# A change to a kernel

A Trainium2 kernel in raw Bass. Each change is traced through the code before it is run; then its result is given, and at the end why.

## The inputs

From the reference program:

~~~python
D_MODEL = 1024
BATCH = 1
SEQ = 256
DEPTH = 4
N_MIXERS = 3
ROPE_THETA = 500000.0
EPS = 1e-6
Q_BLOCK = 128
MASK_VALUE = -1e30
A_HEADS = 8
A_HEAD_DIM = D_MODEL // A_HEADS // 2
A_V_DIM = 2 * A_HEAD_DIM
A_ROT = A_HEAD_DIM // 4
B_HEADS = 16
B_Q_RANK = 384
B_KV_RANK = 256
B_NOPE = 64
B_ROPE = 32
B_V = 64
C_GROUPS = ((128, 1), (512, 4), (2048, 16))
C_HEADS = 16
C_HEAD_DIM = 64
C_ROT = C_HEAD_DIM // 4
C_BLOCK = 64
FFN_DIM = -(-8 * D_MODEL // (3 * 256)) * 256
N_A = (DEPTH + 2) // 3
N_B = (DEPTH + 1) // 3
N_C = DEPTH // 3
DEPTH_2 = 2
POOL_GROUPS = 4
POOL_GROUP_DIM = 64
POOL_WINDOWS = (2, 4, 8, 16)
D_POOL = POOL_GROUPS * POOL_GROUP_DIM
D_CONV = 256
CONV_WIDTH = 31
N_HEADS = 8
N_KV_HEADS = 2
HEAD_DIM = 64
D_ATTN = N_HEADS * HEAD_DIM
D_KV = N_KV_HEADS * HEAD_DIM
IDX_HEADS = 8
IDX_DIM = 64
TOPK_MAX = 256
ROPE_THETA_2 = 10000.0
N_BRANCH = 3
D_IN = sum(IN_SIZES)
D_FF = 2816
FFN_CONV_WIDTH = 3
LN_EPS = 1e-5
DEEPNORM_ALPHA = (2 * DEPTH_2) ** 0.25
def setup_inputs(seed=0):
    out = dict(first_inputs(seed))
    for name, value in second_inputs(seed + 1).items():
        if name != "x":
            out[name + "_2"] = value
    return out
def setup_inputs(seed=0):
    import zlib
    import numpy as np
    out = dict(_drawn_inputs(seed))
    spreads = {}
    factors = {'final_norm': 2.731,
     'a_subln': 2.762,
     'b_q_norm': 8.0,
     'b_kv_norm': 7.553,
     'b_in_2': 5.649,
     'conv_dw_b_2': 8.0,
     'conv_ln_g_2': 8.0,
     'conv_ln_b_2': 21.382,
     'ffn_dw_b_2': 6.285,
     'pool_scale_2': 4.004}
    for name, (base, spread) in spreads.items():
        noise = np.random.default_rng([zlib.crc32(name.encode()), seed]).standard_normal(out[name].shape)
        drawn = base * np.exp(spread * noise) if base else spread * noise
        out[name] = jnp.asarray(drawn.astype(out[name].dtype))
    for name, factor in factors.items():
        out[name] = (out[name] * factor).astype(out[name].dtype)
    return out
~~~

## The kernel

This version passes the check below. Parts that the changes do not touch are left out, as marked.

~~~python
import math
from contextlib import ExitStack
import numpy as np
import concourse.bass as bass
from concourse import mybir
F32 = mybir.dt.float32
F32R = mybir.dt.float32r
I32 = mybir.dt.int32
ALU = mybir.AluOpType
ACT = mybir.ActivationFunctionType
AX = mybir.AxisListType
P = 128
T = 256
NT = T // P
D = 1024
KT = D // P
FFN = 2816
FT = FFN // P
DEPTH, DEPTH_2 = 4, 2
EPS, LN_EPS = 1e-6, 1e-5
ALPHA = (2 * DEPTH_2) ** 0.25
A_HEADS = 8
B_HEADS, B_QR, B_KVR, B_NOPE, B_ROPE, B_V = 16, 384, 256, 64, 32, 64
C_HEADS, C_GROUPS = 16, 3
HD = 64
N_HEADS, N_KV, IDX_HEADS, TOPK = 8, 2, 8, 64
CONV_W, FCW = 31, 3
FF_2 = 2816
POOL_WINDOWS = (2, 4, 8, 16)
FILL, TAKEN, NEG = -3.0e38, float(np.float32(-3.3e38)), -1.0e30
ROTATED_BEFORE_C = 16
SLOTS = 3
UNIT = 2048
BANKS = 8
ROWS = [("attn_norm", 32), ("ffn_norm", 32), ("final_norm", 8), ("a_subln", 2), ("b_q_norm", 3),
# ... lines 36 to 39 left out
Z_POOL, Z_CONV, Z_Q, Z_K, Z_V, Z_QI, Z_KI, Z_WI, Z_GATE = 0, 256, 768, 1280, 1408, 1536, 2048, 2112, 2120
B_ROWS = ([(Z_POOL + P * i, P) for i in range(10)] + [(Z_K, HD), (Z_K + HD, HD)]
          + [(Z_QI + P * i, P) for i in range(4)] + [(Z_KI, HD)] + [(Z_GATE + P * i, P) for i in range(24)])
B_POOL, B_CONV, B_Q, B_K, B_QI, B_KI, B_GATE = 0, 2, 6, 10, 12, 16, 17
def row_starts():
    at, n = {}, 0
    for name, rows in ROWS:
        at[name] = n
        n += rows
    for l in range(DEPTH_2):
        at["b_in", l] = n
        n += len(B_ROWS)
    return at, n
ROW, N_ROWS = row_starts()
ROW_TILES = -(-N_ROWS // P)
class Item:
    def __init__(self, bank, free):
        self.bank, self.free, self.done, self.step_done, self.step_free = bank, free, 0, 0, 0
class Unit:
    def __init__(self, index, loads, span=0, step_done=0):
        self.index, self.loads, self.slot = index, loads, index % SLOTS
        self.span, self.done, self.step_done = span, 0, step_done
    def at(self, i):
        u = Unit(self.index + i * self.span, self.loads)
        u.done = self.done + i * self.step_done
        return u
def build(nc, t, stages=99):
    with ExitStack() as ctx:
        def sb(name, shape, dt=F32, where=None):
            return (where or ctx).enter_context(nc.sbuf_tensor(name, shape, dt))
        def sem(name):
            return ctx.enter_context(nc.semaphore(name))
# ... lines 72 to 81 left out
        tab = sb("tab", [P, 6, T])
        rotm = sb("rotm", [P, 3, P])
# ... lines 84 to 86 left out
        brow = sb("brow", [1, DEPTH_2, 136])
# ... lines 88 to 98 left out
        invf = sb("invf", [P, 1])
# ... lines 100 to 102 left out
        banks = [ctx.enter_context(nc.psum_tensor(f"bank{b}", [P, 512], F32)) for b in range(BANKS)]
        with ExitStack() as area:
            Q = sb("Q", [P, 6144], where=area)
            K = sb("K", [P, 6144], where=area)
            V = sb("V", [P, 6144], where=area)
# ... lines 108 to 110 left out
        with ExitStack() as area:
            G = sb("G", [P, 24 * T], where=area)
            Y = sb("Y", [P, 12 * T], where=area)
# ... lines 114 to 116 left out
            Z = sb("Z", [P, 4352], where=area)
# ... lines 118 to 139 left out
        lamv = K[:, 0:512].rearrange("p (v d) -> p v d", d=HD)
# ... lines 141 to 145 left out
        PADW = 32
# ... lines 147 to 167 left out
        consts_landed = sem("consts_landed")
        consts2_landed = sem("consts2_landed")
        cmask_landed = sem("cmask_landed")
        lam_landed = sem("lam_landed")
# ... lines 172 to 242 left out
        def row_loads(part):
            out = []
            def add(at, src, c0=0, c1=P):
                n, done = src.shape[0], 0
                while done < n:
                    r = at + done
                    m = min(n - done, P - r % P)
                    dst = prow1 if r < P else prow2[:, r // P - 1, :]
                    if (r >= P) == part:
                        out.append((dst[r % P:r % P + m, c0:c1], src[done:done + m, :]))
                    done += m
            for name, rows in ROWS:
                a = t[name]
                if len(a.shape) == 1:
                    a = a.rearrange("(r n) -> r n", n=P)
                elif len(a.shape) == 2:
                    a = a.rearrange("l (r n) -> (l r) n", n=P)
                else:
                    a = a.rearrange("l c (r n) -> (l c r) n", n=P)
                add(ROW[name], a)
            for l in range(DEPTH_2):
                b, at = t["b_in_2"][l], ROW["b_in", l]
                for first, n, col in ((B_POOL, 10, Z_POOL), (B_QI, 4, Z_QI), (B_GATE, 24, Z_GATE)):
                    add(at + first, b[col:col + n * P].rearrange("(r n) -> r n", n=P))
                add(at + B_K, b[Z_K:Z_K + 2 * HD].rearrange("(r n) -> r n", n=P))
                for half in range(2):
                    k0 = Z_K + HD * (1 - half)
                    add(at + B_K + 1, b[k0:k0 + HD].rearrange("(r n) -> r n", n=HD), HD * half, HD * half + HD)
                    add(at + B_KI, b[Z_KI:Z_KI + HD].rearrange("(r n) -> r n", n=HD), HD * half, HD * half + HD)
            return out
        def rows_of(name, l):
            w = t[name] if l is None else t[name][l]
            return w.rearrange("(k p) n -> p k n", p=P)
        def view(width):
            return lambda slot: slot[:, 0:UNIT // width * width].rearrange("p (k n) -> p k n", n=width)
        def block_loads(name, l, n0, width=256, at=0, k=KT):
            w = rows_of(name, l)
            cols = slice(n0, n0 + width) if isinstance(n0, int) else bass.ds(n0, width)
            return [(lambda s, a=a: view(UNIT // k)(s)[:, a:a + k // 2, at:at + width], w[:, a:a + k // 2, cols])
                    for a in (0, k // 2)]
        def deep_loads(name, l, k0, n0=0):
            w = rows_of(name, l)
            return [(lambda s, j=j: view(1024)(s)[:, j, :],
                     w[:, k0 + j, n0:n0 + 1024] if isinstance(k0, int)
                     else w[:, bass.ds(k0 + j, 1), n0:n0 + 1024].rearrange("p k n -> p (k n)")) for j in range(2)]
        def gate_loads(name, l, n0):
            w = rows_of(name, l)
            out = []
            for z in range(2):
                cols = slice(n0 + z * FFN, n0 + z * FFN + P) if isinstance(n0, int) else bass.ds(n0 + z * FFN, P)
                out.append((lambda s, z=z: view(256)(s)[:, :, z * P:(z + 1) * P], w[:, :, cols]))
            return out
        def by_class(x, natural):
            if len(x.shape) == 3:
                return x.rearrange("p m (u c) -> p m c u" if natural else "p m (c u) -> p m c u", c=4)
            return x.rearrange("p (u c) -> p c u" if natural else "p (c u) -> p c u", c=4)
# ... lines 299 to 301 left out
        def _(pe):
# ... lines 303 to 305 left out
            def count(s, n=1):
                tally[s.name] = tally.get(s.name, 0) + n
                return tally[s.name]
            def open_item(bank, released=True):
                if uses[bank]:
                    pe.wait_ge(bank_free[bank], uses[bank])
                uses[bank] += released
                return Item(bank, uses[bank])
            def close(ins, *what):
                n_done[0] += 1
                ins.then_inc(pe_done, 1)
                for w in what:
                    w.done = n_done[0]
            def next_unit(loads):
                u = Unit(total[0], loads)
                total[0] += 1
                units.append(u)
                pe.wait_ge(lo_ready, u.index + 1)
                return u
            def loop_units(loads, n, rounds, per):
                for j in range(n):
                    u = Unit(total[0] + j, lambda r, j=j: loads(r, j), span=n, step_done=per)
                    u.rounds = rounds
                    units.append(u)
                    yield u
            def parts(u, width):
                return view(width)(w_hi[u.slot]), view(width)(w_lo[u.slot])
            def product(out, a, b, first, last):
                for n, (x, y) in enumerate(((a[0], b[0]), (a[0], b[1]), (a[1], b[0]))):
                    mm = nc.tensor.matmul(out, x, y, start=(first and n == 0), stop=(last and n == 2),
                                          skip_group_check=True)
                return mm
            def tiles(outs, w, cols, src, k=KT, gate=None):
                for j in range(k):
                    if gate is not None:
                        pe.wait_ge(h_ready, gate + j + 1)
                    s = [x[:, j, :] for x in src]
                    for m, (o, c) in enumerate(zip(outs, cols)):
                        mm = product(o, [x[:, j, c:c + P] for x in w], s, j == 0 and m == 0, j == k - 1)
                return mm
            def halves(bank):
                return [banks[bank][:, 0:T], banks[bank][:, T:2 * T]]
            def token_major(out, w, cols, tt, k=KT, k0=0, last=True):
                for j in range(k):
                    mm = product(out, [x[:, k0 + j, tt * P:(tt + 1) * P] for x in h], [x[:, j, cols] for x in w],
                                 j == 0, last and j == k - 1)
                return mm
            h = (h_hi, h_lo)
            def stats(bank, col, src, ts):
                for tt in range(NT):
                    for n, j in enumerate(ts):
                        mm = nc.tensor.matmul(banks[bank][:, col + tt:col + tt + 1], src[:, j, tt * P:(tt + 1) * P],
                                              ones[:, 0:1], start=(n == 0), stop=(n == len(ts) - 1))
                return mm
            def spread(bank, at, col):
                for tt in range(NT):
                    mm = nc.tensor.matmul(banks[bank][:, at + tt * P:at + (tt + 1) * P],
                                          rs[:, col + tt:col + tt + 1].to_broadcast([P, P]), ident[:],
                                          start=True, stop=True)
                return mm
# ... lines 366 to 385 left out
            def rows2():
                pe.wait_ge(rows2_landed, 16 * len(row_loads(1)))
                out = []
                for j in range(0, ROW_TILES - 1, 4):
                    r = open_item(j // 4)
                    for jj in range(j, min(j + 4, ROW_TILES - 1)):
                        n = min(P, N_ROWS - (jj + 1) * P)
                        mm = nc.tensor.transpose(banks[r.bank][:, (jj - j) * P:(jj - j) * P + n], prow2[0:n, jj, :],
                                                 ident[0:n, 0:n])
                    close(mm, r)
                    out.append(r)
                items["rows2"] = out
            norm = [None]
            def norm_sums():
                if norm[0]:
                    pe.wait_ge(squares_ready, count(squares_ready, 4))
                    s = open_item(6)
                    close(stats(6, 0, sq, range(KT)), s)
                    items[norm[0]] = [s]
            def norm_spread():
                if norm[0]:
                    pe.wait_ge(rs_ready, count(rs_ready))
                    b = open_item(7)
                    close(spread(7, 0, 0), b)
                    items[norm[0]].append(b)
                    norm[0] = None
            def sums(bank, src, ready):
                x = open_item(bank)
                for j in range(KT):
                    if j % 2 == 0:
                        ready(j // 2)
                    mm = nc.tensor.matmul(banks[bank][:, 0:T], ones[:], src[:, j, :], start=(j == 0), stop=(j == KT - 1))
                close(mm, x)
                return x
            def final():
                x = sums(6, sq, lambda j: pe.wait_ge(squares_ready, count(squares_ready)))
                items["final"] = [x]
            def rotation(r, x, m, n=2 * T, lo=0, hi=P, i=None):
                pe.wait_ge(bank_free[x.bank], x.free if i is None else i * x.step_free + x.free)
                close(nc.tensor.matmul(banks[r.bank][lo:hi, 0:n], rotm[lo:hi, m, lo:hi],
                                       pre[x.pre][lo:hi, 0:n], start=True, stop=True), r)
            def deep(name, l, n_units, src, tag, bank0, ready, looped=False):
# ... lines 428 to 477 left out
            def wo(name, l, tag, bank0, src_items=None):
                base = None if src_items else count(h_ready, 4) - 4
                def ready(n, i):
                    if src_items:
                        x = src_items[n]
                        pe.wait_ge(bank_free[x.bank], x.free)
                    else:
                        pe.wait_ge(h_ready, base + n + 1)
                flat = [x[:].rearrange("p m n -> p (m n)") for x in h]
                deep(name, l, 4, flat, tag, bank0, ready)
# ... lines 488 to 518 left out
                def ready(n, i):
                    pe.wait_ge(hidden_ready, hid0 + 2 * n + 2 if i is None else i * 6 + (hid0 + 2 * n + 2))
                deep(name_down, l, 11, (hid_hi, hid_lo), (tag, "down"), 0, ready, looped=True)
            def transposes(hd, plan, expos):
                pe.wait_ge(probs_ready, count(probs_ready))
                out = []
                for g, moves in enumerate(plan):
                    it = open_item(4 + (hd * len(plan) + g) % 2)
                    for a, b in moves:
                        mm = nc.tensor.transpose(banks[it.bank][:, b:b + P], expos[hd % 3][:, a:a + P], ident[:])
                    close(mm, it)
                    out.append(it)
                return out
            plain = [[(T * tt + kt * P, kt * T + tt * P) for kt in range(2) for tt in range(NT)]]
            def attn_a(i):
# ... lines 534 to 563 left out
                S, TT, O = [], [], []
# ... lines 565 to 605 left out
            def attn_64(tag, heads, score_parts, pv_parts, plan, v_of, masked=True):
                S, TT, O = [], [], []
# ... lines 608 to 637 left out
            def attn_b(i):
# ... lines 639 to 668 left out
                for q in range(4):
# ... lines 670 to 672 left out
                    for m in range(2):
# ... lines 674 to 676 left out
                        for hh in range(2):
                            col = (2 * m + hh) * 96
                            for j in range(3):
                                mm = product(banks[x.bank][0:96, hh * T:(hh + 1) * T], [y[:, j, col:col + 96] for y in w],
                                             [y[:, j, :] for y in h], j == 0, j == 2)
                        close(mm, x, *([u] if m else []))
# ... lines 683 to 689 left out
                for half in range(2):
                    u = next_unit(deep_loads("b_w_kvb", 0, 0, half * 1024))
                    w = parts(u, 1024)
                    for m in range(4):
                        x = open_item(5 + m % 2)
                        for hh in range(2):
                            col = (2 * m + hh) * P
                            for j in range(2):
                                mm = product(halves(x.bank)[hh], [y[:, j, col:col + P] for y in w],
                                             [y[:, 3 + j, :] for y in h], j == 0, j == 1)
                        close(mm, x)
# ... lines 701 to 740 left out
                    def take(bank):
                        pe.wait_ge(bank_free[bank], g * shares[bank] + (uses0[bank] + seen[bank]))
                        seen[bank] += 1
                        x = Item(bank, uses0[bank] + seen[bank])
                        x.step_done, x.step_free = per, shares[bank]
                        return x
# ... lines 747 to 776 left out
                def scores(hd):
                    a = HD * (hd % 2)
                    out = []
                    for tt in range(NT):
                        q0, q1 = tt * P, (tt + 1) * P
                        out.append([(0, T, qT[a:a + HD, hd // 2, q0:q1], kT[a:a + HD, hd // 2, :])]
                                   + [(g * P + P, g * P + 2 * P, qT[a:a + HD, 8 * g + hd // 2, q0:q1],
                                       kT[a:a + HD, 8 * g + hd // 2, q0:q1]) for g in (1, 2)])
                    return out
# ... lines 786 to 788 left out
            def ln(tag, source):
                at = 0 if source and source[0].bank else 4
                if source:
                    m = sums(at, xT, lambda j: pe.wait_ge(bank_free[source[j].bank], source[j].free))
                else:
                    m = sums(at, xT, lambda j: pe.wait_ge(y_ready, 2 * j + 2))
                v = sums(at + 1, sq, lambda j: pe.wait_ge(squares_ready, count(squares_ready)))
                count(ln_ready, KT)
                items[tag] = m, v
            def mix(l):
                gate = count(h_ready, KT) - KT
                it, us = {}, []
                def pair(loads, bank, first=False, cols=(0, P)):
                    u = next_unit(loads)
                    x = open_item(bank)
                    close(tiles(halves(bank)[:len(cols)], parts(u, 256), cols, h, gate=gate if first else None), x, u)
                    us.append(u)
                    return x
                wz = rows_of("w_in_2", l)
                def twice(col, width):
                    return [(lambda s, z=z: view(256)(s)[:, :, width * z:width * (z + 1)], wz[:, :, col:col + width])
                            for z in range(2)]
                it["pool"] = pair(block_loads("w_in_2", l, Z_POOL), 0, first=True)
# ... lines 812 to 817 left out
                for n, (loads, cols) in enumerate(plan):
# ... lines 819 to 821 left out
                    if n:
                        r = open_item(4 + (n - 1) % 2)
                        rotation(r, xs[n - 1], 2, n=T if n == 1 else 2 * T)
                        rr.append(r)
                u = next_unit([(lambda s: view(256)(s)[:, :, 0:P], wz[:, :, Z_V:Z_V + P]),
                               (lambda s: view(256)(s)[:, :, P:P + 8], wz[:, :, Z_WI:Z_WI + 8])])
                v = open_item(2)
                for tt in range(NT):
                    o = banks[2][:, tt * 136:(tt + 1) * 136]
                    token_major(o, parts(u, 256), slice(0, 136), tt, last=False)
                    mm = nc.tensor.matmul(o, ones[0:1, :], brow[0:1, l, :], start=False, stop=True, skip_group_check=True)
                close(mm, v, u)
                us.append(u)
# ... lines 835 to 896 left out
                def flat(*xs):
                    return [x[:].rearrange("p m n -> p (m n)") for x in xs]
# ... lines 899 to 902 left out
                O = items[tag, "O"]
# ... lines 904 to 927 left out
                elif kind == "rms":
                    norm[0] = arg
                elif kind == "A":
                    attn_a(arg)
                elif kind == "B":
                    attn_b(arg)
                elif kind == "C":
                    attn_c(arg)
                elif kind == "ffn":
                    ffn("f_w_gu", "f_w_out", arg, ("ffn", arg))
                    last_add[0] = (("ffn", arg), "down")
                elif kind == "rows2":
                    rows2()
                elif kind == "final":
                    final()
                elif kind in ("ln", "ln_last"):
                    ln(arg, None if arg[0] == "ln_in_g_2" else items[last_add[0]])
                elif kind == "mix":
                    mix(arg)
                    last_add[0] = (("m", arg), "wo")
                elif kind == "ffn2":
                    ffn("w_up_2", "w_down_2", arg, ("ffn2", arg))
                    last_add[0] = (("ffn2", arg), "down")
                elif kind == "end":
                    end()
        @block.sync
        def _(sp):
            sp.dma_start(xrows, t["x"][0].rearrange("(t p) n -> p t n", p=P)).then_inc(x_landed, 16)
            def load(u, loads):
                for dst, src in loads:
                    sp.dma_start(dst(raw[u.slot]), src).then_inc(landed[u.slot], 16)
            n = 0
            while n < len(units):
                u = units[n]
                if n == 1:
                    sp.wait_ge(rows_landed, 16 * len(row_loads(0)))
                if not u.span:
                    if u.index >= SLOTS:
                        sp.wait_ge(lo_ready, u.index + 1 - SLOTS)
                    load(u, u.loads)
                    n += 1
                    continue
                body = units[n:n + u.span]
                first, last = u.rounds
                with sp.Fori(first, last) as i:
                    for b in body:
                        sp.wait_ge(lo_ready, i * b.span + (b.index + 1 - SLOTS))
                        load(b, b.loads(i))
                n += len(body)
            out = t["out"][0].rearrange("(t p) n -> p t n", p=P)
            for g in range(2):
                for x in items["end"][2 * g:2 * g + 2]:
                    sp.wait_ge(bank_free[x.bank], x.free)
                sp.dma_start(out[:, :, 512 * g:512 * (g + 1)], xrows[:, :, 512 * g:512 * (g + 1)]).then_inc(out_stored, 16)
            sp.wait_ge(out_stored, 32)
        @block.gpsimd
        def _(pool):
            gp = nc.gpsimd
            gp.memset(ones[:], 1.0).then_inc(ident_ready, 1)
            gp.memset(ident[:], 0.0).then_inc(ident_ready, 1)
            pool.wait_ge(ident_ready, 2)
            gp.affine_select(out=ident[:], in_=ident[:], compare_op=ALU.not_equal, fill=1.0, base=0,
                             pattern=[[-1, P]], channel_multiplier=1).then_inc(ident_ready, 1)
            for n in range(3):
                gp.memset(idle[:, n:n + 1], 0.0).then_inc(hidden_ready, 1)
            seen_m, seen_b, tiles_before = 0, 0, 0
            def split_hidden():
                def step(j, at, n, i=None):
                    k = tiles_before + n + 1
                    pool.wait_ge(product_ready, k if i is None else i * 3 + k)
                    gp.tensor_copy(hid_hi[:, at], hT[:, j, :]).then_inc(hid_step, 1)
                    pool.wait_ge(hid_step, k if i is None else i * 3 + k)
                    gp.tensor_tensor(hid_lo[:, at], hT[:, j, :], hid_hi[:, at].bitcast(F32),
                                     ALU.subtract).then_inc(hidden_ready, 1)
# ... lines 1002 to 1007 left out
            for kind, arg in phases():
                if kind == "B":
                    seen_b += 1
                    pool.wait_ge(kr_ready, seen_b)
                    gp.tensor_copy(kT[64:96, 0:B_HEADS, :],
                                   kr[64:96, :].unsqueeze(1).to_broadcast([32, B_HEADS, T])).then_inc(kr_spread, 1)
                if kind == "second":
                    pool.wait_ge(area_free, 1)
                    gp.memset(poolw[:], 0.0).then_inc(poolw_zeroed, 1)
# ... lines 1017 to 1057 left out
        def _(act):
            tally = {}
            fn = nc.scalar.activation
            def count(s, n=1):
                tally[s.name] = tally.get(s.name, 0) + n
                return tally[s.name]
            def done(x, i=None):
                act.wait_ge(pe_done, x.done if i is None else i * x.step_done + x.done)
            def freed(x):
                act.wait_ge(bank_free[x.bank], x.free)
            def free(ins, x):
                ins.then_inc(bank_free[x.bank], 1)
            def round_unit(slot, nth, i=None, step=0):
                act.wait_ge(landed[slot], 32 * nth if i is None else i * (32 * step) + 32 * nth)
                nc.scalar.copy(w_hi[slot][:], raw[slot][:]).then_inc(hi_ready, 1)
            def refill(u, i=None):
                if i is None and u.index + SLOTS >= total[0]:
                    return
                done(u, i)
                round_unit(u.slot, u.index // SLOTS + 2, i, u.span // SLOTS)
            late = []
            def refills(tag, hold=False):
                head, loop, tail = items[tag, "units"]
                if hold:
                    late.append((tail or head)[-1])
                    head, tail = (head, tail[:-1]) if tail else (head[:-1], tail)
                for u in head:
                    refill(u)
                if loop and loop[-1].at(2).index + SLOTS < total[0]:
                    with act.Fori(1, 3) as i:
                        for u in loop:
                            refill(u, i)
                elif loop:
                    for u in [u.at(i) for i in (1, 2) for u in loop]:
                        refill(u)
                for u in tail:
                    refill(u)
            for dst, src in row_loads(0):
                act.dma_start(dst, src).then_inc(rows_landed, 16)
            round_unit(0, 1)
            for dst, name in ((tab, "c_tab"), (rotm, "c_rotm"), (invf, "c_invf")):
                act.dma_start(dst[:], t[name]).then_inc(consts_landed, 16)
            for n, name in enumerate(("a_lambda_q1", "a_lambda_k1", "a_lambda_q2", "a_lambda_k2")):
                for l in range(2):
                    act.dma_start(lamv[:, 2 * n + l, :], t[name][l:l + 1, :].to_broadcast([P, HD])).then_inc(lam_landed, 16)
            for (a, b, col) in ((0, P, Z_V), (P, P + 8, Z_WI)):
                act.dma_start(brow[0:1, :, a:b], t["b_in_2"][:, col:col + b - a].unsqueeze(0)).then_inc(consts_landed, 16)
            def second():
                act.wait_ge(angles_ready, 2)
                fn(tabd[:, 1, :], red, ACT.Sin)
                fn(tabd[:, 0, :], scr, ACT.Sin, scale=-1.0, bias=eps[:, 2:3]).then_inc(sines_ready, 1)
            def rms(source, at, ordered):
                freed(items["start"][1])
                for j, x in enumerate(source):
                    freed(x)
                    for k in (2 * j, 2 * j + 1):
                        fn(ordered(h_hi[:, k, :], False), ordered(xT[:, k, :], True), ACT.Identity,
                           scale=pcol[:, at + k:at + k + 1], bias=eps[:, 3:4]).then_inc(hi_part, 1)
                for j in range(4):
                    s = slice(2 * j, 2 * j + 2)
                    fn(ordered(sq[:, s, :], False), ordered(xT[:, s, :], True), ACT.Square).then_inc(squares_ready, 1)
                if late:
                    refill(late.pop())
                else:
                    round_unit(1, 1)
                    round_unit(2, 1)
            def norm_deviation():
                deviation(items[norm[0]][0], ((0, 2, D),))
            def whole_deviation(x, n, e, out):
                done(x)
                free(fn(out, banks[x.bank][:, 0:T], ACT.Sqrt, scale=1.0 / n, bias=eps[:, e:e + 1]), x)
            def deviation(s, spans, e=0):
                done(s)
                for a, b, n in spans:
                    ins = fn(std[:, a:b], banks[s.bank][:, a:b], ACT.Sqrt, scale=1.0 / n, bias=eps[:, e:e + 1])
                free(ins, s)
            norm = [None]
            def round_parts(n, width, scaled=None):
                for k in range(n):
                    if scaled:
                        freed(scaled[k])
                    else:
                        act.wait_ge(to_split, count(to_split))
                    s = slice(width * k, width * (k + 1))
                    nc.scalar.copy(h_hi[:, s, :], hT[:, s, :]).then_inc(hi_part, 1)
            def pair_of(x):
                return banks[x.bank][:].rearrange("p (m n) -> p m n", m=2)
            def attn_a(i):
# ... lines 1146 to 1165 left out
                S, TT, O = items[i, "S"], items[i, "T"], items[i, "O"]
# ... lines 1167 to 1189 left out
            def probs_t(hd, TT):
                if hd >= 2:
                    act.wait_ge(pe_done, TT[hd - 2][-1].used)
                for g, it in enumerate(TT[hd]):
                    done(it)
                    free(nc.scalar.copy(expoT[hd % 2][:, 512 * g:512 * (g + 1)], banks[it.bank][:]), it)
            def attn_64(tag, heads, masked, dst=None, natural=lambda x: x):
                S, TT, O = items[tag, "S"], items[tag, "T"], items[tag, "O"]
# ... lines 1198 to 1219 left out
            def like(b, out):
                return b if len(out.shape) == 3 else b.rearrange("p m (c u) -> p m c u", c=4)
# ... lines 1222 to 1257 left out
            def attn_c(i):
# ... lines 1259 to 1277 left out
                act.dma_start(cmask, t["c_cmask"]).then_inc(cmask_landed, 16)
                act.dma_start(pos_i, t["positions_2"].to_broadcast([P, T])).then_inc(pos_landed, 16)
                attn_64(i, C_HEADS, True, natural=lambda x: x.rearrange("p m (u c) -> p m c u", c=4))
                refills((i, "wo"), True)
            def ffn(tag, before):
                head, body, tail = items[tag, "up"]
                def step(j, n, u, x, i=None):
                    refill(u, i)
                    act.wait_ge(bank_free[x.bank], x.free if i is None else i + x.free)
                    fn(pre[j][:, 0:T], pre[j][:, 0:T], ACT.Silu).then_inc(gate_ready, 1)
# ... lines 1288 to 1308 left out
                def offset(dst, k):
                    act.wait_ge(ln_ready, ready + k + 1)
                    return fn(dst[:, k, :], hT[:, k, :], ACT.Identity, bias=pcol[:, at + k:at + k + 1])
# ... lines 1312 to 1318 left out
            def mix(l):
# ... lines 1320 to 1322 left out
                def offset(dst, x, row, tiles=2, func=ACT.Identity):
                    done(x)
                    for m in range(tiles):
                        ins = fn(dst(m), banks[x.bank][:, m * T:(m + 1) * T], func, bias=pcol[:, b0 + row + m:b0 + row + m + 1])
                    free(ins, x)
                    refill(next(us))
# ... lines 1329 to 1346 left out
                with act.Fori(0, 4) as i:
                    for n, (u, x) in enumerate(it["gates"]):
                        done(x, i)
                        for m in range(2):
                            ins = fn(gates[:, bass.ds(i * 6 + (2 * n + m), 1), :], banks[x.bank][:, m * T:(m + 1) * T].unsqueeze(1),
                                     ACT.Sigmoid, bias=pcol[:, bass.ds(i * 6 + (b0 + B_GATE + 2 * n + m), 1)])
                        free(ins, x)
# ... lines 1354 to 1372 left out
            def ffn2(tag, l, before):
                head, body, tail = items[tag, "up"]
                w, b = ROW["ffn_dw_w_2"] + l * FCW * 44 + 2 * 44, ROW["ffn_dw_b_2"] + l * 44
                def step(n, j, u, x, i=None):
                    def col(at):
                        return pcol[:, at:at + 1] if i is None else pcol[:, bass.ds(i * 3 + at, 1)]
                    k = before + n + 1
                    act.wait_ge(hidden_ready, k if i is None else i * 3 + k)
                    done(x, i)
                    for m, tile in ((0, 0), (1, 22)):
                        ins = fn(pre[j][:, m * T:(m + 1) * T], banks[x.bank][:, m * T:(m + 1) * T], ACT.Identity,
                                 scale=col(w + tile + n), bias=col(b + tile + n))
                    ins.then_inc(taps_started, 1)
                    refill(u, i)
# ... lines 1387 to 1398 left out
            for kind, arg in phases():
                if kind == "lambda":
                    act.wait_ge(lam_sums, 1)
                    fn(lame[:], lams[:], ACT.Exp).then_inc(lam_exps, 1)
                elif kind == "second":
                    second()
                elif kind == "rms":
                    c = arg[1] == "attn_norm" and arg[0] % 3 == 2
# ... lines 1407 to 1429 left out
        def _(dve):
# ... lines 1431 to 1434 left out
            def count(s, n=1):
                tally[s.name] = tally.get(s.name, 0) + n
                return tally[s.name]
            def done(x, i=None):
                dve.wait_ge(pe_done, x.done if i is None else i * x.step_done + x.done)
            def freed(x, i=None):
                dve.wait_ge(bank_free[x.bank], x.free if i is None else i * x.step_free + x.free)
            def free(ins, x):
                ins.then_inc(bank_free[x.bank], 1)
            def link(ins, behind=0):
                steps[0] += 1
                ins.then_inc(dve_step, 1)
                if steps[0] > behind:
                    dve.wait_ge(dve_step, steps[0] - behind)
            def rest(slot, nth, i=None, step=0):
                dve.wait_ge(hi_ready, nth if i is None else i * step + nth)
                v_.tensor_tensor(w_lo[slot][:], raw[slot][:], w_hi[slot][:].bitcast(F32), ALU.subtract).then_inc(lo_ready, 1)
            def refill(u, i=None):
                if i is None and u.index + SLOTS >= total[0]:
                    return
                rest(u.slot, u.index + SLOTS + 1, i, u.span)
# ... lines 1456 to 1467 left out
                elif loop:
                    for u in [u.at(i) for i in (1, 2) for u in loop]:
                        refill(u)
                for u in tail:
                    refill(u)
            def start():
                v_.memset(eps[:, 0:1], EPS)
                v_.memset(eps[:, 1:2], LN_EPS)
                v_.memset(eps[:, 3:4], 0.0)
                link(v_.memset(eps[:, 2:3], math.pi / 2))
                xs, r = items["start"]
                for j, x in enumerate(xs):
                    done(x)
                    free(v_.tensor_copy(xT[:, 2 * j:2 * j + 2, :], banks[x.bank][:].rearrange("p (m n) -> p m n", m=2)), x)
                done(r)
                free(v_.tensor_copy(pcol[:, 0:P], banks[r.bank][:, 0:P]), r)
                freed(r)
                for b in (5, 6):
                    x = items["idle", b]
                    done(x)
                    free(v_.tensor_copy(rot[b - 5][:, 0:P], banks[b][:, 0:P]), x)
                rest(0, 1)
            def lambdas():
                dve.wait_ge(lam_landed, 16 * 8)
                for n in range(2):
                    ins = v_.tensor_tensor(lamp[:, 2 * n:2 * n + 2, :], lamv[:, 4 * n:4 * n + 2, :],
                                           lamv[:, 4 * n + 2:4 * n + 4, :], ALU.mult)
                link(ins)
                v_.tensor_reduce(lams[:], lamp[:], AX.X, ALU.add).then_inc(lam_sums, 1)
                dve.wait_ge(lam_exps, 1)
                link(v_.tensor_tensor(neglam[:], lame[:, 2:4], lame[:, 0:2], ALU.subtract))
                for l in range(2):
                    v_.tensor_scalar(neglam[:, l:l + 1], neglam[:, l:l + 1], -lambda_init(3 * l), None, ALU.add)
                    ins = v_.tensor_scalar(subg[:, l:l + 1], pcol[:, ROW["a_subln"] + l:ROW["a_subln"] + l + 1],
                                           1.0 - lambda_init(3 * l), None, ALU.mult)
                link(ins)
                dve.wait_ge(consts_landed, 16 * 5)
            def second():
                dve.wait_ge(pos_landed, 16)
                v_.tensor_copy(ang, pos_i).then_inc(area_free, 1)
                dve.wait_ge(area_free, 1)
                link(v_.tensor_scalar(ang, ang, invf[:, 0:1], None, ALU.mult))
                link(v_.tensor_scalar(turns, ang, 1.0 / (2 * math.pi), MAGIC, ALU.mult, ALU.add))
                link(v_.tensor_scalar(turns, turns, -MAGIC, None, ALU.add))
                for part in TWO_PI:
                    link(v_.scalar_tensor_tensor(ang, turns, -part, ang, ALU.mult, ALU.add))
                link(v_.tensor_scalar(red, ang, PI_IN, -PI_IN, ALU.min, ALU.max))
                v_.tensor_scalar(turns, red, -1.0, None, ALU.mult).then_inc(angles_ready, 1)
                dve.wait_ge(angles_ready, 1)
                v_.tensor_tensor(scr, turns, red, ALU.max).then_inc(angles_ready, 1)
            def rows2():
                dve.wait_ge(sines_ready, 1)
                dve.wait_ge(consts2_landed, 16)
                for n, x in enumerate(items["rows2"]):
                    done(x)
                    w = min(512, N_ROWS - P - 512 * n)
                    free(v_.tensor_copy(pcol[:, P + 512 * n:P + 512 * n + w], banks[x.bank][:, 0:w]), x)
                for x in items["rows2"]:
                    freed(x)
            def split_rest(n, width, k):
                dve.wait_ge(hi_part, count(hi_part))
                s = slice(width * k, width * (k + 1))
                v_.tensor_tensor(h_lo[:, s, :], hT[:, s, :], h_hi[:, s, :].bitcast(F32), ALU.subtract).then_inc(h_ready, 1)
            def add_pair(j):
                if source[0]:
                    x, xs = source[0][j], xT[:, 2 * j:2 * j + 2, :]
                    done(x)
                    b = banks[x.bank][:].rearrange("p (m n) -> p m n", m=2)
                    if source[1] is None:
                        free(v_.tensor_tensor(xs, xs, b, ALU.add), x)
                    else:
                        free(v_.scalar_tensor_tensor(xs, xs, source[1], b, ALU.mult, ALU.add), x)
            def rms(tag, at, kind):
                ordered = by_class if kind == "C" else lambda x, natural: x
# ... lines 1542 to 1557 left out
            def deviations():
                freed(items[norm[0]][0])
                v_.reciprocal(rs[:, 0:2], std[:, 0:2]).then_inc(rs_ready, 1)
            def spread_out(dst, table=None):
                b = items[norm[0]][1]
                done(b)
                r = banks[b.bank][:, 0:T]
                if table is None:
                    free(v_.tensor_copy(dst, r), b)
                else:
                    free(v_.tensor_tensor(dst, table, r.unsqueeze(1).to_broadcast([P, 2, T]), ALU.mult), b)
                freed(b)
            def final():
                for j in range(4):
                    add_pair(j)
                if late:
                    refill(late.pop())
                x = items["final"][0]
                freed(x)
                link(v_.reciprocal(hT[:, 7, :], hT[:, 6, :]))
                at = ROW["final_norm"]
                for k in range(KT):
                    v_.scalar_tensor_tensor(xT[:, k, :], xT[:, k, :], pcol[:, at + k:at + k + 1], hT[:, 7, :],
                                            ALU.mult, ALU.mult).then_inc(y_ready, 1)
            def rotate(n, x, r, dst, cos, sin, i=None, lo=0, hi=P, tiles=2, ready=rot_ready):
# ... lines 1583 to 1585 left out
                def wide(tb):
                    return tb[lo:hi, :].unsqueeze(1).to_broadcast(shape)
                p3 = pre[x.pre][lo:hi, 0:w].rearrange("p (m n) -> p m n", m=tiles)
                r3 = rot[n % 2][lo:hi, 0:w].rearrange("p (m n) -> p m n", m=tiles)
# ... lines 1590 to 1594 left out
            def attn_a(i):
# ... lines 1596 to 1598 left out
                for n, u in enumerate(us):
                    refill(u)
                    if n == 1:
                        spread_out(hT[:, 0:2, :], tab[:, 0:2, :])
                    if 1 <= n <= 8:
                        rotate(n, xs[n - 1], rr[n - 1], qT[:, 2 * n - 2:2 * n, :], hT[:, 0, :], hT[:, 1, :])
                S = items[i, "S"]
# ... lines 1606 to 1642 left out
            def attn_64(tag, heads, mask=None, dst=None, scale=None, natural=lambda x: x):
                S, TT, O = items[tag, "S"], items[tag, "T"], items[tag, "O"]
# ... lines 1645 to 1688 left out
            def attn_b(i):
# ... lines 1690 to 1693 left out
                for n, x in enumerate(items[i, "raw"]):
                    done(x)
                    if n < 2:
                        free(v_.tensor_tensor(latT[:, 2 * n:2 * n + 2, :], banks[x.bank][:].rearrange("p (m n) -> p m n", m=2),
                                              hT[:, 7, :].unsqueeze(1).to_broadcast([P, 2, T]), ALU.mult), x)
                        if n == 1:
                            refill(us[1])
# ... lines 1701 to 1715 left out
                refill(us[2])
                rotate(0, items[i, "raw"][2], items[i, "krot"], kr[64:96, :].unsqueeze(1), tab[:, 2, :], tab[:, 3, :],
                       lo=64, hi=96, tiles=1, ready=kr_ready)
                for n, (x, r) in enumerate(zip(items[i, "qk"], items[i, "rot"])):
                    if n % 2 == 0:
                        if n:
                            refill(us[2 + n // 2])
                    rotate(n + 1, x, r, qT[0:96, 2 * n:2 * n + 2, :], tab[:, 2, :], tab[:, 3, :], hi=96)
                for u in us[6:9]:
                    refill(u)
# ... lines 1726 to 1728 left out
            def attn_c(i):
                us, xs, rr = items[i, "units"], items[i, "qk"], items[i, "rot"]
                deviations()
                spread_out(hT[:, 0:2, :], tab[:, 4:6, :])
                with dve.Fori(0, C_GROUPS) as g:
                    for n, u in enumerate(us):
# ... lines 1735 to 1743 left out
            def ffn(tag, before):
                head, body, tail = items[tag, "up"]
                g0 = count(gate_ready, FT) - FT
                def step(j, n, u, x, i=None):
                    done(x, i)
                    free(v_.tensor_tensor(pre[j].rearrange("p (m n) -> p m n", m=2),
                                          banks[x.bank][:].rearrange("p (m n) -> p m n", m=2),
                                          hT[:, 4, :].unsqueeze(1).to_broadcast([P, 2, T]), ALU.mult), x)
                    refill(u, i)
                    k = g0 + n + 1
                    dve.wait_ge(gate_ready, k if i is None else i * 3 + k)
                    k = before + n + 1
                    dve.wait_ge(hidden_ready, k if i is None else i * 3 + k)
                    v_.tensor_tensor(hT[:, j, :], pre[j][:, T:2 * T], pre[j][:, 0:T], ALU.mult).then_inc(product_ready, 1)
# ... lines 1758 to 1768 left out
            def ln(tag, last):
# ... lines 1770 to 1773 left out
                for j in range(4):
                    xs = xT[:, 2 * j:2 * j + 2, :]
                    ins = v_.scalar_tensor_tensor(xs, banks[m.bank][:, 0:T].unsqueeze(1).to_broadcast([P, 2, T]), -1.0 / D,
                                                  xs, ALU.mult, ALU.add)
                    if j < 3:
# ... lines 1779 to 1796 left out
            def mix(l):
# ... lines 1798 to 1829 left out
                for u in us[0:4]:
                    refill(u)
                dsts = (kidT.unsqueeze(1), qiT[:, 0:2, :], qiT[:, 2:4, :], kdT, qD[:, 0:2, :], qD[:, 2:4, :])
                for n, (x, r, dst) in enumerate(zip(it["qk"], it["rot"], dsts)):
                    refill(us[4 + n])
# ... lines 1835 to 1849 left out
                def topk():
                    for tt in range(NT):
                        dve.wait_ge(score_masked, count(score_masked))
                        src = score[:, tt, :]
                        for _ in range(TOPK // 8):
                            link(v_.max(m8[:], src))
                            link(v_.match_replace(work[:, tt, :], m8[:], src, TAKEN))
                            src = work[:, tt, :]
                            yield
                        link(v_.tensor_scalar(src, src, TAKEN, 1.0, ALU.is_equal, ALU.subtract))
                        v_.tensor_scalar(src, src, -NEG, None, ALU.mult).then_inc(picked, 1)
                        yield
# ... lines 1862 to 1886 left out
                done(m_)
                v_.tensor_tensor(conv_y[:], conv_y[:], banks[m_.bank][:, 0:T].unsqueeze(1).to_broadcast([P, 2, T]),
                                 ALU.add).then_inc(centred, 1)
                freed(v)
# ... lines 1891 to 1925 left out
            def ffn2(tag, l, before):
# ... lines 1927 to 1931 left out
                def step(n, j, u, x, i=None):
                    def col(at):
                        return pcol[:, at:at + 1] if i is None else pcol[:, bass.ds(i * 3 + at, 1)]
                    if i is not None or n:
# ... lines 1936 to 1939 left out
                    for m, tile in ((0, 0), (1, 22)):
                        o, b = pre[j][:, m * T:(m + 1) * T], banks[x.bank][:, m * T:(m + 1) * T]
                        v_.scalar_tensor_tensor(o[:, 1:], b[:, :T - 1], col(w + 44 + tile + n), o[:, 1:], ALU.mult,
                                                ALU.add).then_inc(dve_step, 1)
                    for m, tile in ((0, 0), (1, 22)):
                        o, b = pre[j][:, m * T:(m + 1) * T], banks[x.bank][:, m * T:(m + 1) * T]
                        at = chain0 + 2 * n + m + 1
                        dve.wait_ge(dve_step, at if i is None else i * 6 + at)
                        ins = v_.scalar_tensor_tensor(o[:, 2:], b[:, :T - 2], col(w + tile + n), o[:, 2:], ALU.mult, ALU.add)
                    free(ins, x)
                    refill(u, i)
                def make(j, n, i):
                    at = g0 + n + 1
                    dve.wait_ge(gate_ready, at if i is None else i * 3 + at)
                    at = before + n + 1
                    dve.wait_ge(hidden_ready, at if i is None else i * 3 + at)
                    v_.tensor_tensor(hT[:, j, :], pre[j][:, 0:T], pre[j][:, T:2 * T], ALU.mult).then_inc(product_ready, 1)
# ... lines 1957 to 1968 left out
            for kind, arg in phases():
                if kind == "start":
                    start()
                elif kind == "lambda":
                    lambdas()
                elif kind == "second":
                    second()
                elif kind == "rms":
                    c = "ABC"[arg[0] % 3] if arg[1] == "attn_norm" else None
# ... lines 1978 to 2006 left out
def lambda_init(i):
    return 0.8 - 0.6 * math.exp(-0.3 * i)
TWO_PI = (6.28125, float(np.float32(0.0019340515136718750)),
          2 * math.pi - 6.28125 - float(np.float32(0.0019340515136718750)))
MAGIC = 12582912.0
PI_IN = 3.1415925
def constants():
    f = np.float32
    def rope(rot_dim):
        pos = np.arange(T, dtype=f)
        inv = (f(500000.0) ** (-np.arange(0, rot_dim, 2, dtype=f) / f(rot_dim))).astype(f)
        ang = (pos[:, None] * inv[None, :]).astype(f)
        return np.cos(ang).astype(f), np.sin(ang).astype(f)
    def tables(cos, sin, starts, rows):
        r = cos.shape[1]
        c, s = np.ones((P, T), f), np.zeros((P, T), f)
        for a in starts:
            for z in range(2):
                c[a + z * r:a + (z + 1) * r] = cos.T
                s[a + z * r:a + (z + 1) * r] = sin.T
        return c, s
    def swap(starts, r):
        w = np.zeros((P, P), f)
        for a in starts:
            for d in range(r):
                w[a + r + d, a + d] = -1.0
                w[a + d, a + r + d] = 1.0
        return w
    ca, sa = tables(*rope(16), (0, 64), P)
    cb, sb_ = tables(*rope(32), (64,), P)
    order = np.arange(T).reshape(T // 4, 4).T.reshape(T)
    tab = np.stack([ca, sa, cb, sb_, ca[:, order], sa[:, order]], 1)
    rotm = np.stack([swap((0, 64), 8), swap((64,), 16), swap((0, 64), 32)], 1)
    cmask = np.empty((P, NT, 4 * P), f)
    for tt in range(NT):
# ... lines 2042 to 2046 left out
    for g, win in enumerate(POOL_WINDOWS):
        cnt[HD * (g % 2):HD * (g % 2) + HD, g // 2] = 1.0 / np.minimum(np.arange(T) + 1, win)
    invf = f(10000.0) ** (-np.arange(32, dtype=f) / f(32))
    return {"c_tab": tab, "c_rotm": rotm, "c_cmask": cmask.reshape(P, NT * 4 * P), "c_inv_cnt": cnt,
            "c_invf": np.tile(invf.astype(f), 4)[:, None]}
_INS = ["x", "attn_norm", "ffn_norm", "final_norm", "a_w_qkv", "a_lambda_q1", "a_lambda_k1", "a_lambda_q2",
        "a_lambda_k2", "a_subln", "a_w_o", "b_w_a", "b_q_norm", "b_kv_norm", "b_w_qb", "b_w_kvb", "b_w_o",
        "c_w_qkv", "c_w_o", "f_w_gu", "f_w_out", "positions_2", "ln_in_g_2", "ln_in_b_2", "w_in_2", "b_in_2",
        "pool_w_2", "pool_scale_2", "w_pool_out_2", "conv_dw_w_2", "conv_dw_b_2", "conv_ln_g_2", "conv_ln_b_2",
        "w_conv_out_2", "w_attn_out_2", "w_o_2", "ln1_g_2", "ln1_b_2", "w_up_2", "ffn_dw_w_2", "ffn_dw_b_2",
        "w_down_2", "ln2_g_2", "ln2_b_2"]
def kernel(**inputs):
# ... lines 2059 to 2062 left out
    for name, a in [*((n, inputs[n]) for n in _INS), *constants().items()]:
        a = np.ascontiguousarray(a)
        arrays[f"in_{name}"] = a
        t[name] = nc.dram_tensor(f"in_{name}", a.shape, mybir.dt.from_np(a.dtype), kind="ExternalInput").ap()
    t["out"] = nc.dram_tensor("out", (1, T, D), F32, kind="ExternalOutput").ap()
# ... lines 2068 to 2071 left out
~~~

## The check

Each version is built for the chip and then run in the instruction-level simulator with its race detector on. The run must end, and the outputs must be finite and agree with the reference within bounds. A version can fail by a data race, a semaphore race, a deadlock, NaN or inf, wrong values, a read of memory that it has not written, or a refusal by the build. The simulator fills memory that was never written with NaN and refuses most reads of bytes that still belong to an earlier tile.

## Change 1, to the kernel above

~~~diff
--- before.py
+++ after.py
@@ -961,6 +961,14 @@
                 u = units[n]
                 if n == 1:
                     sp.wait_ge(rows_landed, 16 * len(row_loads(0)))
+                    for dst, name in ((tab, "c_tab"), (rotm, "c_rotm"), (invf, "c_invf")):
+                        sp.dma_start(dst[:], t[name]).then_inc(consts_landed, 16)
+                    for n, name in enumerate(("a_lambda_q1", "a_lambda_k1", "a_lambda_q2", "a_lambda_k2")):
+                        for l in range(2):
+                            sp.dma_start(lamv[:, 2 * n + l, :], t[name][l:l + 1, :].to_broadcast([P, HD])).then_inc(lam_landed, 16)
+                if n == 2:
+                    for (a, b, col) in ((0, P, Z_V), (P, P + 8, Z_WI)):
+                        sp.dma_start(brow[0:1, :, a:b], t["b_in_2"][:, col:col + b - a].unsqueeze(0)).then_inc(consts_landed, 16)
                 if not u.span:
                     if u.index >= SLOTS:
                         sp.wait_ge(lo_ready, u.index + 1 - SLOTS)
@@ -1095,13 +1103,6 @@
             for dst, src in row_loads(0):
                 act.dma_start(dst, src).then_inc(rows_landed, 16)
             round_unit(0, 1)
-            for dst, name in ((tab, "c_tab"), (rotm, "c_rotm"), (invf, "c_invf")):
-                act.dma_start(dst[:], t[name]).then_inc(consts_landed, 16)
-            for n, name in enumerate(("a_lambda_q1", "a_lambda_k1", "a_lambda_q2", "a_lambda_k2")):
-                for l in range(2):
-                    act.dma_start(lamv[:, 2 * n + l, :], t[name][l:l + 1, :].to_broadcast([P, HD])).then_inc(lam_landed, 16)
-            for (a, b, col) in ((0, P, Z_V), (P, P + 8, Z_WI)):
-                act.dma_start(brow[0:1, :, a:b], t["b_in_2"][:, col:col + b - a].unsqueeze(0)).then_inc(consts_landed, 16)
             def second():
                 act.wait_ge(angles_ready, 2)
                 fn(tabd[:, 1, :], red, ACT.Sin)
@@ -1501,8 +1502,9 @@
                     ins = v_.tensor_scalar(subg[:, l:l + 1], pcol[:, ROW["a_subln"] + l:ROW["a_subln"] + l + 1],
                                            1.0 - lambda_init(3 * l), None, ALU.mult)
                 link(ins)
+                dve.wait_ge(consts_landed, 16 * 3)
+            def second():
                 dve.wait_ge(consts_landed, 16 * 5)
-            def second():
                 dve.wait_ge(pos_landed, 16)
                 v_.tensor_copy(ang, pos_i).then_inc(area_free, 1)
                 dve.wait_ge(area_free, 1)
~~~

### Trace

1. The diff, hunk by hunk.
- Hunk 1 (SP `while` loop): at `n == 1` it adds three DMAs into `tab`, `rotm`, `invf` on `consts_landed`, and eight DMAs into `lamv` (a view of `K`) on `lam_landed` under `for n, name in enumerate(...)`. At `n == 2` it adds two DMAs into `brow` on `consts_landed`. It touches the Python name `n`, which also indexes `units`.
- Hunk 2 (ACT): the same thirteen DMAs are removed from the ACT queue.
- Hunk 3 (DVE): the wait at the end of `lambdas` drops from `16 * 5` to `16 * 3`; `second` gains `dve.wait_ge(consts_landed, 16 * 5)`.

2. Does the new `for n, name in enumerate(...)` collide with the loop counter? The SP function sets `n = 0`, runs `while n < len(units):`, takes `u = units[n]`, and advances with `n += 1` or `n += len(body)`. The inserted `for` statement sits in the same function, so it rebinds the same local `n`. In the ACT function the same lines stood outside any loop over `n`. After four names, `n` is left at 3.

3. The SP loop by hand.
- Trip 1: `n = 0`, `u = units[0]`. Neither `if` fires. The passing ACT code rounds units 0, 1 and 2 singly with `round_unit(0, 1)`, `round_unit(1, 1)`, `round_unit(2, 1)`, and the looped branch would wait on `b.index + 1 - SLOTS`, negative for index 0 or 1; these first units come from `next_unit` with span 0. `load` issues two DMAs into `raw[0]`, `landed[0]` reaches 32, `n = 1`.
- Trip 2: `u = units[1]`. Wait on `rows_landed`, three constant DMAs, eight `lamv` DMAs, `n = 3`. `if n == 2` is false. `u` is still unit 1, index 1 below `SLOTS`, so it loads into `raw[1]`, `landed[1]` reaches 32. `n += 1` gives 4.
- Trip 3: `u = units[4]`. Slot `4 % 3 = 1`. It waits `lo_ready >= u.index + 1 - SLOTS = 2`, then loads into `raw[1]`, `landed[1]` reaches 64.
- Trip 4: `units[5]`, slot 2, waits `lo_ready >= 3`.
`n` only grows, so it never equals 2 at the test. Units 2 and 3 are never loaded, and the two `brow` DMAs are never emitted.

4. What waits on unit 2? ACT's first `rms` finds `late` empty and runs `round_unit(1, 1)` and `round_unit(2, 1)`. The second one is `act.wait_ge(landed[slot], 32 * nth ...)` with slot 2, `nth = 1`: `landed[2] >= 32`. The only printed increment of `landed` is in SP's `load`. With unit 2 skipped, the first load into slot 2 is unit 5.

5. Can unit 5 be issued? It needs `lo_ready >= 3`. The increment of `lo_ready` is in DVE's `rest`, behind `dve.wait_ge(hi_ready, nth ...)`. The third `rest` needs `hi_ready >= 3`. `hi_ready` is raised by the copy in `round_unit`: 1 after slot 0, 2 after slot 1, and 3 only after `round_unit(2, 1)`, which is held at `landed[2] >= 32`. So SP waits for DVE, DVE waits for ACT, ACT waits for SP. The values stop at `landed[2] = 0`, `hi_ready = 2`, `lo_ready = 2`. PE's `next_unit` for index 2 waits `lo_ready >= 3`, which is never met. The cycle depends on no timing.

6. Is something else met before the stall? The accesses that run first are taken in turn.
- Unit 4 into `raw[1]`: it waits `lo_ready >= 2`, raised by the second `rest`, which reads `raw[1]` after ACT's copy of it through `hi_ready >= 2`. Both readers of unit 1 have finished, so the overwrite is ordered.
- `landed[1] >= 32` on ACT: unit 4's increments are issued only after `lo_ready >= 2`, which follows that wait, so only unit 1's two DMAs can meet it.
- `raw[2]`, never written: its readers are ACT's copy and DVE's `rest`, both behind the blocked waits, so no unwritten byte is read.
- `raw[0]` for unit 3: `refill` of unit 0 calls `round_unit(0, 2)` later in ACT's order than the blocked `round_unit(2, 1)`, and is not reached.

7. Can `dve.wait_ge(consts_landed, 16 * 3)` be met by different increments? As the diff intends, five DMAs would share the semaphore with no wait between the first three and the `brow` pair. The Trainium skill's page "DMA: Bandwidth & Descriptors" warns that completion is not first-in first-out for one issuing engine and that, with several DMAs in flight on one semaphore, a partial count can be filled by a later DMA's early increments. Had all five been emitted, 48 of 80 would be a partial count. By step 3 only `tab`, `rotm` and `invf` are emitted, so the total is 48 and the wait asks for the full total. That suspicion is removed by the `n` collision itself.

8. The wait in `second`: `consts_landed >= 80` against a total of 48 can never pass. It is a second certain hang, but it lies later in the phases, and the engines stop at unit 2. PE's read `brow[0:1, l, :]` in `mix` would be of unwritten bytes and is likewise out of reach.

9. The `lamv` loads: destination `lamv[:, 2 * n + l, :]` runs over indices 0 to 7 within the inner loop, as before, and `lam_landed` totals 128, matching `dve.wait_ge(lam_landed, 16 * 8)`. The writers of `K` in attention come after `lambdas` on the consuming side as in the old order; the moved DMAs are still fenced by that full wait.

10. Legality: the moved DMAs are plain float32 copies with no cast or accumulate; the same page puts ACT and SP both on HWDGE, so the operands, the broadcast source included, are allowed from SP. No buffer is added. The removed ACT block held no waits, only increments.

11. The bodies of `phases`, `attn_a`, `start` on PE and DVE's `rms` are partly left out; steps 3 to 5 use only printed lines for `landed`, `hi_ready` and `lo_ready`.

12. Weighing: the skipped load of unit 2 closes a wait cycle among SP, DVE and ACT on every schedule, early in the first layer. The unreachable count of 80 comes later. No partial count on `consts_landed` arises, because the `brow` DMAs are absent, and the accesses before the stall are ordered. The forecast is a deadlock at `round_unit(2, 1)` waiting for `landed[2] >= 32`.

Verdict before the run: it deadlocks (chance of passing: 2 in 100).

### Result

The version deadlocked.

~~~text
DeadlockException: Deadlock detected!
simulate(): machine quiescent with 37 timeline(s) still parked — deadlock:
  core 0 I-12294: parked on SemWait { wait: SyncWait { sync_type: semaphore, id: 113, ant_name: Some("lo_ready"), wait_mode: sem_ge_imm, wait_value: Some(3), wait_reg: None }, receive_overhead_ns: 0 }
  core 0 I-13683: parked on SemWait { wait: SyncWait { sync_type: semaphore, id: 146, ant_name: Some("product_ready"), wait_mode: sem_ge_imm, wait_value: Some(1), wait_reg: None }, receive_overhead_ns: 35 }
  core 0 I-14384: parked on SemWait { wait: SyncWait { sync_type: semaphore, id: 111, ant_name: Some("weights_landed2"), wait_mode: sem_ge_imm, wait_value: Some(32), wait_reg: None }, receive_overhead_ns: 8 }
[cut]
~~~

## Trying a fix

Steps 2 to 5 found this: the inserted loop leaves n at 3, so unit 2 is skipped. `weights_landed2` at 32 is likely `landed[2]`; `lo_ready` at 3 and `product_ready` at 1 follow. The message is cut. Step 7's partial count may need a cure once `brow` loads.

~~~diff
--- before.py
+++ after.py
@@ -964,8 +964,9 @@
                     for dst, name in ((tab, "c_tab"), (rotm, "c_rotm"), (invf, "c_invf")):
                         sp.dma_start(dst[:], t[name]).then_inc(consts_landed, 16)
-                    for n, name in enumerate(("a_lambda_q1", "a_lambda_k1", "a_lambda_q2", "a_lambda_k2")):
+                    for v, name in enumerate(("a_lambda_q1", "a_lambda_k1", "a_lambda_q2", "a_lambda_k2")):
                         for l in range(2):
-                            sp.dma_start(lamv[:, 2 * n + l, :], t[name][l:l + 1, :].to_broadcast([P, HD])).then_inc(lam_landed, 16)
+                            sp.dma_start(lamv[:, 2 * v + l, :], t[name][l:l + 1, :].to_broadcast([P, HD])).then_inc(lam_landed, 16)
                 if n == 2:
+                    sp.wait_ge(consts_landed, 16 * 3)
                     for (a, b, col) in ((0, P, Z_V), (P, P + 8, Z_WI)):
                         sp.dma_start(brow[0:1, :, a:b], t["b_in_2"][:, col:col + b - a].unsqueeze(0)).then_inc(consts_landed, 16)
~~~

With `v` as the loop name, `n` advances through 1, 2 and 3, unit 2 loads and all thirteen DMAs are issued. The new SP wait needs only three transfers already issued, so it cannot deadlock, and it places the `brow` increments after the 48 that `lambdas` counts; `second` then meets 80. The remaining risk is a left-out reader of `tab`, `rotm` or `brow` that relied on ACT's order or on the earlier full count. That seems small. Chance of passing: 88 in 100.

The patched version passed the check.

The run confirms that the fault is gone and that `consts_landed` reaches the 80 that `second` awaits; the patched version was not run on a chip. The rename cures the hang; the SP wait places the `brow` increments after the 48. With the wait, unit 2's loads are issued only after the first three constants land. A separate semaphore for the `brow` pair would avoid that.

## Why change 1 failed

One rule decides the hang, and a second concerns what the patch also orders. A `for` target rebinds the function's local name; the passing kernel kept this loop in ACT's function, outside any loop over `n`. A wait for part of a semaphore's total is safe when the increments that it leaves out are ordered after those that it counts, or after the wait itself; before the change `lambdas` asked for all five DMAs. The cycle follows from the emitted counts alone, so a chip would hang too (not run).

The trace in hindsight. Step 3 drops a term: the looped wait is `i * b.span + (b.index + 1 - SLOTS)`, so it is not shown to be negative for index 0 or 1. Step 3's span 0 for the first units, step 5's second and third calls of `rest`, step 8's place of `second` in the phases and step 9's order of `K` writers rested on left-out lines. Step 11 is therefore wrong to say that steps 3 to 5 use only printed lines for these semaphores: the calls that raise `lo_ready` a second and a third time are not printed.

Step 8's second hang, 48 against `16 * 5` = 80, is gone in the patched version: five DMAs are emitted. Step 7's partial count would have returned with the `brow` pair.

To carry over. When a block with its own `for` variable is moved into another function or loop, compare that name with the enclosing loop's counter and run the trips by hand. Then follow each skipped load to the semaphore wait that counts it, and recheck any hazard that the skipped lines had hidden.
